# A change to a kernel

A Trainium2 kernel in raw Bass. Each change is traced through the code before it is run; then its result is given, and at the end why.

## The inputs

From the reference program:

~~~python
D_MODEL = 1024
BATCH = 1
SEQ = 512
DEPTH = 1
N_MEM = 256
XATTN_HEADS = 4
XATTN_HEAD_DIM = D_MODEL // XATTN_HEADS
D_FF = 2816
GLA_HEADS = 4
GLA_DK = 64
GLA_DV = 128
GLA_KEY_W = GLA_HEADS * GLA_DK
GLA_VAL_W = GLA_HEADS * GLA_DV
GATE_RANK = 16
GATE_TAU = 16.0
CHUNK = 64
CONV_W = 512
CONV_K = 3
D_MIX = GLA_VAL_W + CONV_W
EPS = 1e-6
IN_SPLITS = (GLA_KEY_W, GLA_KEY_W, GLA_VAL_W, GLA_VAL_W, GATE_RANK, GATE_RANK,
             CONV_W, CONV_W, CONV_W)
D_IN = sum(IN_SPLITS)
DEPTH_2 = 2
N_MIXERS = 2
N_META = 16
N_HEADS = 16
QK_NOPE_DIM = 64
QK_ROPE_DIM = 32
QK_HEAD_DIM = QK_NOPE_DIM + QK_ROPE_DIM
V_HEAD_DIM = 64
Q_LORA_RANK = 384
KV_LORA_RANK = 256
ROPE_THETA = 10000.0
Q_BLOCK = 128
POOL_WINDOWS = (2, 4, 8, 16)
N_POOL_GROUPS = len(POOL_WINDOWS)
POOL_GROUP_DIM = D_MODEL // N_POOL_GROUPS
CONV_WIDTH = 3
NORM_EPS = 1e-6
N_MLA_LAYERS = len(range(0, DEPTH_2, N_MIXERS))
N_POOL_LAYERS = DEPTH_2 - N_MLA_LAYERS
_drawn_inputs = setup_inputs
def setup_inputs(seed=0):
    out = dict(first_inputs(seed))
    for name, value in second_inputs(seed + 1).items():
        if name != "x":
            out[name + "_2"] = value
    return out
def setup_inputs(seed=0):
    import zlib
    import numpy as np
    out = dict(_drawn_inputs(seed))
    spreads = {}
    factors = {'ffn1_norm': 3.031,
     'gla_norm': 5.481,
     'conv_b': 3.444,
     'xattn_norm': 8.0,
     'mem_norm': 7.861,
     'ffn2_norm': 5.431,
     'ffn_conv_b_2': 5.291}
    for name, (base, spread) in spreads.items():
        noise = np.random.default_rng([zlib.crc32(name.encode()), seed]).standard_normal(out[name].shape)
        drawn = base * np.exp(spread * noise) if base else spread * noise
        out[name] = __import__('jax').numpy.asarray(drawn.astype(out[name].dtype))
    for name, factor in factors.items():
        out[name] = (out[name] * factor).astype(out[name].dtype)
    return out
~~~

## The kernel

This version passes the check below. Parts that the changes do not touch are left out, as marked.

~~~python
from contextlib import ExitStack
import numpy as np
import concourse.bass as bass
from concourse import mybir
F32 = mybir.dt.float32
F32R = mybir.dt.float32r
U32 = mybir.dt.uint32
ALU = mybir.AluOpType
ACT = mybir.ActivationFunctionType
AX = mybir.AxisListType
P = 128
D = 1024
KD = D // P
# ... lines 14 to 19 stand in the diff
QW = (NEAR + S3 // 2, S3 // 2)
KPAD = 5 * P
F = 2816
FT = F // P
PARTS = ((0, 8), (8, 8), (16, 6))
SEVEN_PARTS = ((0, 6), (6, 8), (14, 8))
EPS = 1e-6
MEM = 256
XH_HEADS, XHD = 4, 256
GH, GDK, GDV, CHUNK = 4, 64, 128, 64
NCH = S1 // CHUNK
MH, NOPE, ROPE, VD = 16, 64, 32, 64
QL, KVL = 384, 256
MLA_SCALE = float((NOPE + ROPE) ** -0.5)
WINDOWS = (2, 4, 8, 16)
RAW, SPLIT = 4, 2
SLOT = 8 * P
NEG = -float(2 ** 127)
LOG_EXP_SET = 6
C_ID, C_ONE, C_MF, C_MB, C_NEG, C_NEGM, C_DUP, C_ROPE, C_COR, C_RST = 0, 128, 256, 384, 512, 640, 656, 784, 1312, 1376
C_END = 1888
GROUP_ROWS = (
    (("ffn1_norm", 0, 8), ("mix_norm", 0, 8), ("xattn_norm", 0, 8), ("mem_norm", 0, 8), ("ffn2_norm", 0, 8),
     ("final_norm", None, 8), ("norm_mix_pre_2", 0, 8), ("norm_mix_pre_2", 1, 8), ("norm_mix_post_2", 0, 8),
     ("norm_mix_post_2", 1, 8), ("norm_ffn_pre_2", 0, 8), ("norm_ffn_pre_2", 1, 8), ("norm_ffn_post_2", 0, 8),
     ("norm_ffn_post_2", 1, 8), ("pool_scale_2", 0, 8), ("mla_q_norm_2", 0, 3), ("mla_kv_norm_2", 0, 2)),
    (("gate_fwd_b", 0, 2), ("gate_bwd_b", 0, 2), ("gla_norm", 0, 4), ("conv_w", (0, 0), 4), ("conv_w", (0, 1), 4),
     ("conv_w", (0, 2), 4), ("conv_b", 0, 4)),
    (("ffn_conv_w_2", (0, 0), 44), ("ffn_conv_w_2", (0, 1), 44)),
    (("ffn_conv_w_2", (0, 2), 44), ("ffn_conv_b_2", 0, 44)),
    (("ffn_conv_w_2", (1, 0), 44), ("ffn_conv_w_2", (1, 1), 44)),
    (("ffn_conv_w_2", (1, 2), 44), ("ffn_conv_b_2", 1, 44)),
)
def constant_tile():
    c = np.zeros((P, C_END), np.float32)
    p = np.arange(P)[:, None]
    f = np.arange(P)[None, :]
    c[:, C_ID:C_ID + P] = p == f
    c[:, C_ONE:C_ONE + P] = 1.0
    same = (p // CHUNK) == (f // CHUNK)
    c[:, C_MF:C_MF + P] = same & (p <= f)
    c[:, C_MB:C_MB + P] = same & (p >= f)
    c[:, C_NEG:C_NEG + P] = np.where(f > p, NEG, 0.0)
    c[:, C_NEGM:C_NEGM + META] = np.where(f[:, :META] > p, NEG, 0.0)
    c[:, C_DUP:C_DUP + P] = (p >= NOPE) & (f >= NOPE) & (p % ROPE == f % ROPE)
    half = ROPE // 2
    inv = (1.0 / (np.float32(10000.0) ** (np.arange(0, ROPE, 2, dtype=np.float32) / np.float32(ROPE)))).astype(np.float32)
    ang = inv[:, None] * np.arange(S2, dtype=np.float32)[None, :]
    cos, sin = np.cos(ang).astype(np.float32), np.sin(ang).astype(np.float32)
    c[:NOPE, C_ROPE:C_ROPE + S2] = 1.0
    c[NOPE:NOPE + ROPE, C_ROPE:C_ROPE + S2] = np.concatenate([cos, cos])
    c[NOPE + ROPE:, C_ROPE:C_ROPE + S2] = np.concatenate([-sin, sin])
    for g, w in enumerate(WINDOWS):
        t = np.arange(1, 17, dtype=np.float32)
        c[:, C_COR + 16 * g:C_COR + 16 * (g + 1)] = w / np.minimum(t, w)
    c[:, C_RST:C_RST + S1] = (np.arange(S1) % CHUNK != 0)
    return c
class Signal:
    def __init__(self, sem):
        self.sem = sem
        self.order = {}
        self.done = 0
    def declare(self, *keys):
        for k in keys:
            assert k not in self.order, k
            self.order[k] = len(self.order) + 1
    def at(self, key):
        return self.order[key]
    def inc(self, ins, key):
        self.done += 1
        assert self.order[key] == self.done, (key, self.done)
        ins.then_inc(self.sem, 1)
    def wait(self, eng, key):
        eng.wait_ge(self.sem, self.order[key])
class Unit:
    def __init__(self, kt, cols, src, form=None):
        self.kt, self.cols, self.src, self.form = kt, cols, src, form
        self.raw_cols = cols // P * (NOPE + ROPE) if form == "rotary" else cols
class Seven:
    def __init__(self, n, nt, f0, inv, index, last, x_form):
        self.n, self.nt, self.f0, self.inv, self.index = n, nt, f0, inv, index
        self.end, self.final = n + 2 * nt, nt - 1
        self.b_hi, self.b_lo, t_hi, t_lo = x_form
        self.t_hi, self.t_lo = (t[:, 0:4096].rearrange("p (f k w) -> p f k w", f=4, k=4) for t in (t_hi, t_lo))
        if last is None:
            self.prods = self.his = self.lo_pools = self.lo_dves = self.sums = self.snaps = self.outs = 0
        else:
            self.prods, self.his = last.prods + 7 * last.nt - 1, last.his + 7 * last.nt - 1
            self.lo_pools, self.lo_dves = last.lo_pools + 3 * last.nt - 1, last.lo_dves + 4 * last.nt
            self.sums, self.snaps, self.outs = last.sums + 4 * last.nt, last.snaps + 4 * last.nt - 1, last.outs + 3 * last.nt
class Loop:
    def __init__(self, count, units):
        assert len(units) == 4
        self.count, self.units = count, units
def build(nc, A, out):
    ctx = ExitStack()
    with ctx:
        program(nc, ctx, A, out)
def program(nc, ctx, A, out):
    def sb(name, shape, dt=F32, scope=ctx):
# ... lines 120 to 128 stand in the diff
    const = sb("const", [P, C_END])
    cols = sb("cols", [P, len(GROUP_ROWS), P])
    acc = sb("acc", [P, S2])
    sq = sb("sq", [P, 2, S2])
    ms = sb("ms", [P, S2 + 8])
    rn = sb("rn", [P, S2 + 8])
    post_t = sb("post_t", [P, 3, S2 + 8])
    rt, sd = post_t[:, 0, :], post_t[:, 1, :]
    fin_g = sb("fin_g", [P, KD])
    meta_t = sb("meta_t", [P, KD, META])
# ... lines 139 to 144 stand in the diff
        for g, group in enumerate(GROUP_ROWS):
            at = 0
            for nm, ix, rows in group:
                if nm == name and ix == index:
                    return cols[:, g, bass.ds(at + tile, n)] if not isinstance(tile, int) else cols[:, g, at + tile:at + tile + n]
                at += rows
        raise KeyError(name)
    start = ExitStack()
    rows = sb("rows", [P, len(GROUP_ROWS), P], scope=start)
    x_in = sb("x_in", [P, S1 // P, D], scope=start)
    meta_in = sb("meta_in", [META, D], scope=start)
# ... lines 156 to 169 stand in the diff
    st_scope = ExitStack()
    sf_hi = sb("sf_hi", [P, 4, 512], F32R, st_scope)
    sf_lo = sb("sf_lo", [P, 4, 512], F32R, st_scope)
    st_scope.close()
    mix = ExitStack()
    q_in = sb("q_in", [P, 4, S1], scope=mix)
    k_in = sb("k_in", [P, 4, S1], scope=mix)
    kst_tok = sb("kst_tok", [P, 4, 4, P], scope=mix)
    v_tok = sb("v_tok", [P, 4, GH * GDV], scope=mix)
    cu = sb("cu", [P, 4, S1 + 2], scope=mix)
    cv = sb("cv", [P, 4, S1], scope=mix)
    r_act = sb("r_act", [P, 4, S1], scope=mix)
    gate_w = sb("gate_w", [32, 512], scope=mix)
    mtmp = sb("mtmp", [P, 2, S1], scope=mix)
    dec = sb("dec", [P, 4, NCH], scope=mix)
    tot = sb("tot", [P, 4, NCH], scope=mix)
    mix_a = ExitStack()
    zz = sb("zz", [32, S1], scope=mix_a)
    t1 = sb("t1", [P, 4, S1], scope=mix_a)
    t2 = sb("t2", [P, 4, S1], scope=mix_a)
    t3 = sb("t3", [P, 4, S1], scope=mix_a)
    qs = sb("qs", [P, 2, S1], scope=mix_a)
    ks = sb("ks", [P, 2, S1], scope=mix_a)
    mix_a.close()
    mix_c = ExitStack()
    state = sb("state", [P, 4, NCH, GDV], scope=mix_c)
    att = sb("att", [P, 2, 2, S1], scope=mix_c)
    o_gla = sb("o_gla", [P, 2, S1], scope=mix_c)
    o_sq = sb("o_sq", [P, 2, S1], scope=mix_c)
    mix_c.close()
    mix.close()
    mix_o = ExitStack()
    sb("q_k_v_place", [P, 4 * 4 * S1], scope=mix_o)
    wo_hi = sb("wo_hi", [P, SLOT], F32R, mix_o)
    wo_lo = sb("wo_lo", [P, SLOT], F32R, mix_o)
    mix_o.close()
    xat = ExitStack()
    mem_in = sb("mem_in", [P, 2, D], scope=xat)
    m_hi = sb("m_hi", [P, KD, MEM], F32R, xat)
    m_lo = sb("m_lo", [P, KD, MEM], F32R, xat)
    m_acc = sb("m_acc", [P, MEM], scope=xat)
    m_sq = sb("m_sq", [P, 2, MEM], scope=xat)
    m_ms = sb("m_ms", [P, MEM + 2], scope=xat)
    m_sd = sb("m_sd", [P, MEM + 2], scope=xat)
    m_rn = sb("m_rn", [P, MEM + 2], scope=xat)
    m_rt = sb("m_rt", [P, MEM + 2], scope=xat)
    sb("xat_room", [P, 248], scope=xat)
    xk = sb("xk", [P, KD, MEM], scope=xat)
    xv = sb("xv", [P, 2, D], scope=xat)
    xq = sb("xq", [P, KD, S1], scope=xat)
    xp = sb("xp", [P, 3, MEM], scope=xat)
    xpt = sb("xpt", [P, 2, 2, S1], scope=xat)
    xst = sb("xst", [P, 16, 4], scope=xat)
    xat.close()
# ... lines 224 to 230 stand in the diff
    mla = ExitStack()
    v4 = sb("v4", [P, 2, 5, 4 * VD], scope=mla)
    r_kv = sb("r_kv", [P, KPAD], scope=mla)
# ... lines 234 to 241 stand in the diff
    k8 = sb("k8", [P, 8, S2], scope=mla)
    pr = sb("pr", [P, 2, 15 * P], scope=mla)
    pt = sb("pt", [P, 4, 5, P], scope=mla)
    mla.close()
    skew = ExitStack()
# ... lines 247 to 271 stand in the diff
    f_sum = sb("f_sum", [P, S1 // P, 4], scope=end)
    end.close()
    NT = S1 // P
    flat = lambda t: t[:, :, :].rearrange("p k s -> p (k s)")
    M_tok = flat(M)[:, 0:NT * D].rearrange("p (t d) -> p t d", t=NT)
    e_hi, e_lo = ([flat(t)[:, i * SLOT:(i + 1) * SLOT] for i in range(2)] for t in (XHI, XLO))
    gain_row = flat(sq)[:, 0:D]
    QA, QB = slice(0, QW[0]), slice(QW[0], S2)
    SQM = [flat(sq)[:, i * QW[0]:(i + 1) * QW[0]] for i in range(2)]
    ws_row = ws[:, :, :, :].rearrange("p a b s -> p (a b s)")
    SQA = [ws_row[:, i * QW[0]:(i + 1) * QW[0]] for i in range(KD - 1)] + [SQM[0]]
    SQC = [ws_row[:, i * S3:(i + 1) * S3] for i in range(4)]
    SQB = [flat(sq)[:, 2 * QW[0]:2 * QW[0] + QW[1]], flat(sq)[:, 2 * QW[0] + QW[1]:2 * S2], acc[:, 0:QW[1]],
           acc[:, QW[1]:2 * QW[1]], fin_rn[:, 0:QW[1]]]
    PS = [ctx.enter_context(nc.psum_tensor(f"PS{i}", [P, 2, 512], F32)) for i in range(4)]
    raw_loaded = [sem(f"raw_loaded{s}") for s in range(RAW)]
    hi_done = sem("hi_done")
    lo_done = sem("lo_done")
    unit_summed = sem("unit_summed")
    unit_read = sem("unit_read")
    x_hi = sem("x_hi")
    x_lo = sem("x_lo")
    sq_done = sem("sq_done")
    acc_done = sem("acc_done")
    norm_sum = sem("norm_sum")
    norm_ms = sem("norm_ms")
    norm_sd = sem("norm_sd")
    meta_hi = sem("meta_hi")
    meta_lo = sem("meta_lo")
    fin_sd = sem("fin_sd")
    silu_done = sem("silu_done")
    hid_prod = sem("hid_prod")
    hid_hi = sem("hid_hi")
    hid_lo = sem("hid_lo")
    conv_tap = sem("conv_tap")
    conv_mid = sem("conv_mid")
    conv_done = sem("conv_done")
    post_scaled = sem("post_scaled")
    post_added = sem("post_added")
    const_in = sem("const_in")
    rows_in = sem("rows_in")
    scores_masked = sem("scores_masked")
    gain_in = sem("gain_in")
    rest_in = sem("rest_in")
    x_loaded = [sem(f"x_loaded{t}") for t in range(S1 // P)]
    mem_loaded = sem("mem_loaded")
    meta_loaded = sem("meta_loaded")
    small_in = sem("small_in")
    out_done = sem("out_done")
    dve_step = sem("dve_step")
    act_step = sem("act_step")
    mla_zero = sem("mla_zero")
    x_ready = Signal(sem("x_ready"))
    x_ready_act = Signal(sem("x_ready_act"))
    cols_ready = sem("cols_ready")
    turned = Signal(sem("turned"))
    pe_mix = Signal(sem("pe_mix"))
    act_mix = Signal(sem("act_mix"))
    dve_mix = Signal(sem("dve_mix"))
    pe_x = Signal(sem("pe_x"))
    act_x = Signal(sem("act_x"))
    dve_x = Signal(sem("dve_x"))
    pe_m = Signal(sem("pe_m"))
    job_summed = Signal(sem("job_summed"))
    job_read = Signal(sem("job_read"))
    act_m = Signal(sem("act_m"))
    dve_m = Signal(sem("dve_m"))
    pe_h = Signal(sem("pe_h"))
    act_h = Signal(sem("act_h"))
    dve_h = Signal(sem("dve_h"))
    pe_q = Signal(sem("pe_q"))
    act_q = Signal(sem("act_q"))
    dve_q = Signal(sem("dve_q"))
    act_end = Signal(sem("act_end"))
    dve_end = Signal(sem("dve_end"))
    out_ready = sem("out_ready")
# ... lines 348 to 433 left out
    phase("mla", mla_units)
# ... lines 435 to 447 left out
    O_OUT = PHASE["mla"] + 6 + 3 * MH // 4
# ... lines 449 to 460 left out
    HELD.update({N_POOL + 2 + i: (t[:, 6, 0:512], t[:, 7, 0:512]) for i, t in enumerate((h_hi, h_lo))})
# ... lines 462 to 465 left out
    for name, inv, x_form in (("ffn1", 0, (XHI, XLO, flat(x2_hi), flat(x2_lo))), ("ffn2", 1, (x2_hi, x2_lo, flat(XHI), flat(XLO)))):
# ... lines 467 to 470 left out
    for z in SEVENS:
        i = 7 * z.nt % 8
        HELD[z.end] = sf_hi[:, i:i + 2, :].rearrange("p a m -> p (a m)"), sf_lo[:, i:i + 2, :].rearrange("p a m -> p (a m)")
    seven_of = {m: z for z in SEVENS for m in range(z.n, z.end)}
    after_seven = {z.end + i: z for z in SEVENS for i in range(RAW)}
# ... lines 476 to 546 left out
    def seven_lo_wait(eng, z, v, i):
        if (v, i) == (z.final, 6):
            eng.wait_ge(lo_done, 2 * z.end)
# ... lines 550 to 553 left out
    def seven_hi_wait(eng, z, v, i):
        if (v, i) == (z.final, 6):
            eng.wait_ge(hi_done, 2 * z.end)
        else:
            eng.wait_ge(st_hi, z.his + 7 * v + i + 1)
    def seven_prod_wait(eng, z, v, i):
        if (v, i) == (z.final, 6):
            eng.wait_ge(unit_summed, z.end)
# ... lines 562 to 658 left out
    def hi(m, blk):
        return XHI[:, m, 0:width(blk)]
    def lo(m, blk):
        return XLO[:, m, 0:width(blk)]
# ... lines 663 to 692 left out
    def pe_norm(pe, s, pair, blk):
        pe.wait_ge(acc_done, KD * s + KD)
        for ps, c, w in outs_of(pair, blk):
            ins = nc.tensor.matmul(ps, ones, acc[:, c:c + w], start=True, stop=True)
# ... lines 697 to 749 left out
    def dve_acc(dve, s, m, j, w):
        dve.wait_ge(sq_done, m + (KD * s + 1))
        if static(m) and m == 0:
            nc.vector.tensor_copy(acc[:, 0:w], sq[:, 0, 0:w]).then_inc(acc_done, 1)
        else:
            dve.wait_ge(acc_done, m + KD * s)
            nc.vector.tensor_tensor(acc[:, 0:w], acc[:, 0:w], sq[:, j % 2, 0:w], ALU.add).then_inc(acc_done, 1)
# ... lines 757 to 786 left out
    def gain_of(name, index):
        return lambda m: column(name, index, m)
# ... lines 789 to 869 left out
    def dve_rows(dve, link):
# ... lines 871 to 876 left out
        pre = column("norm_mix_pre_2", 0, 0, KD)
# ... lines 878 to 881 left out
        nc.vector.tensor_tensor(fin_g[:, :], column("final_norm", None, 0, KD), pre, ALU.mult).then_inc(cols_ready, 1)
# ... lines 883 to 907 left out
    def pe_row_product(m, k, t, c, start, stop):
# ... lines 909 to 911 left out
        nc.tensor.matmul(ps, h_hi[:, k, ts], s_hi[:, cs], start=start, stop=False)
        nc.tensor.matmul(ps, h_hi[:, k, ts], s_lo[:, cs], start=False, stop=False)
        return nc.tensor.matmul(ps, h_lo[:, k, ts], s_hi[:, cs], start=False, stop=stop)
# ... lines 915 to 991 left out
    def pe_ffn(pe, name, blk, inv, s, d):
        n = PHASE[name]
        def start_sum(k):
            if k == 4:
                pe.wait_ge(acc_done, KD * (S_FFN1 + 1))
                nc.tensor.matmul(PS[3][:, 1, :], ones, acc[:, 0:S1], start=True, stop=True).then_inc(norm_sum, 1)
        for pi, (f0, nt) in enumerate(SEVEN_PARTS if blk == 1 else PARTS):
# ... lines 999 to 1024 left out
            def down(it, n=n, f0=f0, nt=nt, z=z):
# ... lines 1026 to 1028 left out
                for j, k0, k1 in steps:
# ... lines 1030 to 1034 left out
                    pe_unit(pe, n + j, it, FLAT[n + j], lambda k: h_hi[:, k, 0:width(blk)],
                            lambda k: h_lo[:, k, 0:width(blk)], outs_of((n + j) % 4, blk), ready,
# ... lines 1037 to 1069 left out
    def act_seven(act, z):
# ... lines 1071 to 1095 left out
        def split(v, a):
            act.wait_ge(hid_prod, g0 + v + a)
            nc.scalar.activation(h_hi[:, v - 1 + a, 0:S1], hidden_bank(z, a), ACT.Copy).then_inc(hid_hi, 1)
        for v in range(z.nt):
            for i in range(7):
# ... lines 1101 to 1118 left out
                elif i == 1:
                    seven_prod_wait(act, z, v, 0)
                    act.wait_ge(raw_loaded[z.end % RAW], 16 * (z.end // RAW + 1))
                    for d, r, _ in hi_lo_pieces(z.end, 0, FLAT[z.end], 0):
# ... lines 1123 to 1127 left out
        act_hi(act, z.end + 1, 0, FLAT[z.end + 1])
# ... lines 1129 to 1138 left out
    def act_ffn(act, name, blk, inv, s, after):
# ... lines 1140 to 1142 left out
        for pi, (f0, nt) in enumerate(SEVEN_PARTS if blk == 1 else PARTS):
# ... lines 1144 to 1162 left out
            def up(it, n=n, pi=pi, f0=f0, count=count):
                for a in range(2):
# ... lines 1165 to 1200 left out
                    nc.scalar.activation(h_hi[:, a + 2 * it, 0:w], hid[:, 0:w], ACT.Copy).then_inc(hid_hi, 1)
# ... lines 1202 to 1241 left out
    def tap(layer, j, f):
        if j < 3:
            return column("ffn_conv_w_2", (layer, j), f)
        return column("ffn_conv_b_2", layer, f)
# ... lines 1246 to 1264 left out
    def dve_seven(dve, z):
# ... lines 1266 to 1283 left out
        def product(v, a):
            dve.wait_ge(st_out, z.outs + 3 * v + 3)
            dve.wait_ge(silu_done, g0 + v + a)
            if a and v == z.final:
                dve.wait_ge(unit_read, z.end)
# ... lines 1289 to 1292 left out
        def low(v, a):
            dve.wait_ge(hid_hi, g0 + v + a)
            nc.vector.tensor_tensor(h_lo[:, v - 1 + a, 0:S1], hidden_bank(z, a), h_hi[:, v - 1 + a, 0:S1].bitcast(F32),
# ... lines 1296 to 1353 left out
    def dve_ffn(dve, link, name, blk, inv, s, after):
# ... lines 1355 to 1364 left out
        for pi, (f0, nt) in enumerate(SEVEN_PARTS if blk == 1 else PARTS):
# ... lines 1366 to 1381 left out
            def up(it, n=n, f0=f0, pi=pi, nt=nt):
                for a in range(2):
# ... lines 1384 to 1401 left out
                    nc.vector.tensor_tensor(h_lo[:, a + 2 * it, 0:w], hid[:, 0:w], h_hi[:, a + 2 * it, 0:w].bitcast(F32),
# ... lines 1403 to 1550 left out
    def pe_mixer(pe):
# ... lines 1552 to 1559 left out
        for t in range(4):
            ins = nc.tensor.matmul(PS[pr_][:, 1, t:t + 1], acc[:, t * P:(t + 1) * P], ones[:, 0:1], start=True, stop=True)
# ... lines 1562 to 1751 left out
    def act_mixer(act):
# ... lines 1753 to 1761 left out
        gb = [column("gate_fwd_b" if i < 2 else "gate_bwd_b", 0, i % 2) for i in range(4)]
# ... lines 1763 to 1791 left out
        for j in range(4):
            hi_to(act, n + 17 + j + 2)
            dve_mix.wait(act, ("u", j))
            act_mix.inc(nc.scalar.activation(cv[:, j, :], cu[:, j, 1:S1 + 1], ACT.Identity,
                                             scale=column("conv_w", (0, 1), j), bias=column("conv_b", 0, j)), ("tap", j))
# ... lines 1797 to 1846 left out
    def dve_mixer(dve, link):
# ... lines 1848 to 1862 left out
        for i in range(4):
            dve_mix.inc(nc.vector.tensor_scalar(t2[:, i, :], SIDE[i], column("gate_fwd_b" if i < 2 else "gate_bwd_b", 0, i % 2),
# ... lines 1865 to 1933 left out
        def side_taps(j):
            act_mix.wait(dve, ("tap", j))
            link(nc.vector.scalar_tensor_tensor(cv[:, j, :], cu[:, j, 0:S1], column("conv_w", (0, 0), j), cv[:, j, :],
                                                ALU.mult, ALU.add))
            link(nc.vector.scalar_tensor_tensor(cv[:, j, :], cu[:, j, 2:S1 + 2], column("conv_w", (0, 2), j), cv[:, j, :],
# ... lines 1939 to 1968 left out
        def normed(h):
# ... lines 1970 to 1973 left out
            dve_mix.inc(nc.vector.scalar_tensor_tensor(o_gla[:, h % 2, :], PS[(n + 21 + h) % 4][:, 0, :],
                                                       column("gla_norm", 0, h), OSD[h], ALU.mult, ALU.mult), ("oread", h))
# ... lines 1976 to 2231 left out
    def act_fin_split(act, m, j):
        if static(m) and m == 0:
            act.wait_ge(cols_ready, 4)
            nc.scalar.activation(XHI[:, :, 0:META], meta_t[:, :, :], ACT.Copy).then_inc(meta_hi, 1)
        nc.scalar.activation(XHI[:, m, META:S2], xt(m, 1), ACT.Identity, scale=fin_gain(m)).then_inc(x_hi, 1)
        act_square(act, S_FIN, m, j, xt(m, 1), S1)
    def dve_fin_split(dve, m, j):
        if static(m) and m == 0:
            dve.wait_ge(meta_hi, 1)
            nc.vector.tensor_tensor(XLO[:, :, 0:META], meta_t[:, :, :], XHI[:, :, 0:META].bitcast(F32),
                                    ALU.subtract).then_inc(meta_lo, 1)
        dve.wait_ge(x_hi, m + (KD * D_MLA + 1))
        nc.vector.scalar_tensor_tensor(XLO[:, m, META:S2], xt(m, 1), fin_gain(m), XHI[:, m, META:S2].bitcast(F32), ALU.mult,
                                       ALU.subtract).then_inc(x_lo, 1)
        dve_acc(dve, S_FIN, m, j, S1)
    def act_fin(act):
        for k in range(KD):
            if k == KD // 2:
                hi_to(act, PHASE["mla"] + 2)
            act.wait_ge(acc_done, KD * S_MLA + k - 1)
            nc.scalar.activation(sq[:, k % 2, 0:S1], xt(k, 1), ACT.Square, scale=G_FIN(k)).then_inc(sq_done, 1)
        hi_to(act, PHASE["mla"] + 3)
        act.wait_ge(norm_ms, S_MLA + 1)
        act_rsqrt(act, sd[:, 0:S2], ms[:, 0:S2]).then_inc(norm_sd, 2)
    def dve_fin(dve, link):
        dve.wait_ge(norm_sum, len([x for x in range(S_FIN + 1) if x not in PE_SUMMED]))
        fin_sum = PS[(PHASE["mla"] + 2) % 4][:, 0, :]
        nc.vector.tensor_scalar(fin_ms, fin_sum, 1.0 / D, EPS, ALU.mult, ALU.add).then_inc(norm_ms, 1)
        link(nc.vector.memset(ms[:, 0:META], EPS))
        nc.vector.tensor_copy(acc[:, 0:META], meta_sq[:, :])
        dve.wait_ge(norm_ms, S_FIN + 1)
        link(nc.vector.tensor_scalar(ms[:, META:S2], fin_ms, EPS, None, ALU.mult))
        for k in range(KD):
            dve.wait_ge(sq_done, KD * S_MLA + k + 1)
            to = acc[:, META:S2]
# ... lines 2267 to 2272 left out
        nc.vector.scalar_tensor_tensor(two(ms[:, 0:S2]), psv((PHASE["mla"] + 3) % 4, 2), 1.0 / D, two(ms[:, 0:S2]), ALU.mult,
# ... lines 2274 to 2324 left out
        return JOB_BANKS[at] if at < len(JOB_BANKS) else LATE_BANK
    def job_bank(job):
        pair, c = bank_at(JOBS.index(job))
        return PS[pair][:, c, :]
    def job_ahead(job):
        at = JOBS.index(job)
        same = [i for i in range(at) if bank_at(i) == bank_at(at)]
        return JOBS[same[-1]] if same else None
    def job_wait(eng, job, n, signal, unit_signal):
        if job.last:
            eng.wait_ge(unit_signal, n + job.unit + 1)
        else:
            signal.wait(eng, (job.kind, job.at))
    SCORES_AT = {4: (2, 0), 6: (2, 1), 7: (3, 0), 9: (3, 1)}
    def scores_at(x):
        if x % (2 * NI) not in SCORES_AT:
            return None
        d, g = SCORES_AT[x % (2 * NI)]
        h = 2 * (x // (2 * NI)) + d
        return (h, g) if h < MH else None
    def pe_mla_order():
        o = [("s", h, g) for h in range(2) for g in range(2)]
        for x in range(len(SEQ)):
            o.append(("t", x))
            if scores_at(x):
                o.append(("s",) + scores_at(x))
            if x % 2 == 0 and x:
                o.append(("pv", x // 2 - 1))
        return o + [("pv", len(SEQ) // 2 - 1)]
    PROBS_AT = {0: ((1, 1),), 1: ((1, 3),), 2: ((1, 0),), 5: ((2, 4),), 6: ((2, 2), (2, 1)), 7: ((2, 3),),
                8: ((2, 0), (3, 4)), 9: ((3, 2),)}
    PROBS_FIRST = ((0, 4), (0, 2), (0, 1), (0, 3), (0, 0), (1, 4), (1, 2))
    def probs_at(x):
        return [(2 * (x // (2 * NI)) + d, j) for d, j in PROBS_AT.get(x % (2 * NI), ()) if 2 * (x // (2 * NI)) + d < MH]
    def evac_at(x):
        p, i = x // (2 * NI), x % (2 * NI)
        if i == 5:
            return (p, 1)
        if i == 2 and p:
            return (p - 1, 0)
        return None
    def act_mla_order():
        o = [("p",) + at for at in PROBS_FIRST]
        for x in range(len(SEQ)):
            o.append(("tc", x))
            o += [("p",) + at for at in probs_at(x)]
            if evac_at(x):
                o.append(("oh",) + evac_at(x))
        return o + [("oh", PAIRS - 1, 0)]
    MAXIMA_AT = {0: (1, 1), 5: (2, 0), 7: (2, 1), 8: (3, 0)}
    def maxima_at(x):
        if x % (2 * NI) not in MAXIMA_AT:
            return None
        d, g = MAXIMA_AT[x % (2 * NI)]
        h = 2 * (x // (2 * NI)) + d
        return (h, g) if h < MH else None
    SCALED_AT = {6: ((2, 4), (2, 2)), 7: ((2, 1),), 8: ((2, 3),), 9: ((2, 0), (3, 4)), 0: ((1, 2),), 1: ((1, 1),),
                 2: ((1, 3),), 3: ((1, 0),)}
    SCALED_FIRST = ((0, 4), (0, 2), (0, 1), (0, 3), (0, 0))
    def scaled_at(x):
        return [(2 * (x // (2 * NI)) + d, j) for d, j in SCALED_AT.get(x % (2 * NI), ()) if 2 * (x // (2 * NI)) + d < MH]
    def dve_mla_order():
        o = [("max", 0, j) for j in GROUPS[0] + GROUPS[1]] + [("pn",) + at for at in SCALED_FIRST]
        o += [("max", 1, j) for j in GROUPS[0]] + [("pn", 1, 4)]
        for x in range(len(SEQ)):
            if maxima_at(x):
                h, g = maxima_at(x)
                o += [("max", h, j) for j in GROUPS[g]]
            o += [("pn",) + at for at in scaled_at(x)]
            if evac_at(x):
                o.append(("ol",) + evac_at(x))
        return o + [("ol", PAIRS - 1, 0)]
    pe_m.declare("qsum", "sums", "dup", *pe_mla_order())
    act_m.declare(*[(a, t) for t in range(5) for a in ("chi", "csq")], "qsd", "kvsd", "krope", *act_mla_order())
    dve_m.declare(*[(a, t) for t in range(4) for a in ("clo", "cacc")], ("clo", 4), "qms", ("cacc", 4), "kr", "kvms", "ct",
                  "rkv",
# ... lines 2401 to 2407 stand in the diff
    flat_cq = cq[:, :, :].rearrange("p t w -> p (t w)")
    kv_ms, kv_sd = flat_cq[:, 0:S2 + 5], flat_cq[:, S2 + 6:2 * S2 + 11]
    def pe_mla(pe):
        n = PHASE["mla"]
        for j in range(6):
            if j == 0:
                pe.wait_ge(meta_lo, 1)
            if j == 2:
                pe.wait_ge(norm_ms, S_FIN + 1)
            if j == 3:
                pe.wait_ge(norm_ms, S_MLA + 1)
            def ready(k, j=j):
                if j == 0:
                    pe.wait_ge(x_lo, KD * D_MLA + k + 1)
                if j == 2 and k == 5:
                    pe_norm(pe, S_MLA, (n + 3) % 4, 2).then_inc(norm_sum, 1)
                if j == 5 and k == 2:
                    pe.wait_ge(unit_read, n + 4)
                    dve_m.wait(pe, ("cacc", 2))
                    for ps, c, w in outs_of(0, 2):
                        ins = nc.tensor.matmul(ps, ones, acc[:, c:c + w], start=True, stop=True)
                    pe_m.inc(ins, "qsum")
            pe_unit(pe, n + j, 0, FLAT[n + j], lambda k: hi(k, 2), lambda k: lo(k, 2), outs_of((n + j) % 4, 2), ready)
            if j == 0:
                pe.wait_ge(unit_read, n)
                pe_norm(pe, S_FIN, (n + 2) % 4, 1).then_inc(norm_sum, 1)
        pe.wait_ge(unit_read, n + 5)
        dve_m.wait(pe, ("cacc", 4))
        for ps, c, w in outs_of(1, 2):
            nc.tensor.matmul(ps, ones, r_kv[:, c:c + w], start=True, stop=True)
        pe.wait_ge(mla_zero, 1)
        dve_m.wait(pe, "qms")
        for j in range(5):
            ins = nc.tensor.matmul(PS[0][:, 0, j:j + 1], r_kv[:, j * P:(j + 1) * P], ones[:, 0:1], start=True, stop=True)
        pe_m.inc(ins, "sums")
        n += 6
        pe.wait_ge(unit_read, n)
        for job in FIRST_JOBS[:2]:
            pe_job(pe, n, job)
        dve_m.wait(pe, "kr")
        for ps, c, w in outs_of(3, 2):
            ins = nc.tensor.matmul(ps, const[NOPE:, C_DUP:C_DUP + P], q4[NOPE:, 1, c:c + w], start=True, stop=True)
        pe_m.inc(ins, "dup")
        dve_m.wait(pe, "kvms")
        for i, job in enumerate(FIRST_JOBS[2:], 2):
            if i == KEY_BANK:
                act_m.wait(pe, "krope")
            pe_job(pe, n, job)
        for g in range(2):
            pe_scores(pe, n, 0, g)
        for job in PRE_JOBS[:3]:
            pe_job(pe, n, job)
        for g in range(2):
            pe_scores(pe, n, 1, g)
        pe_job(pe, n, PRE_JOBS[3])
        job_wait(pe, PRE_JOBS[3], n, job_read, unit_read)
        for x in range(len(SEQ)):
            pe_turn(pe, x)
            if scores_at(x):
                pe_scores(pe, n, *scores_at(x))
            for job in JOB_AT[x]:
                pe_job(pe, n, job)
            if x % 2 == 0 and x:
                pe_values(pe, n, x // 2 - 1)
            if x in EARLY_OUT:
                pe_mla_out(pe, n + 3 * MH // 4, *EARLY_OUT[x])
        pe_values(pe, n, len(SEQ) // 2 - 1)
        n += 3 * MH // 4
        act_m.wait(pe, ("p", MH - 1, GROUPS[1][-1]))
        pe_out_half(pe, n, 1, 0, ks=range(KD - 1))
        dve_m.wait(pe, ("ol", PAIRS - 1, 0))
        pe_mla_out(pe, n, 0, range(KD - 1, KD))
        pe_h.inc(pe_out_half(pe, n, 1, 0, ks=range(KD - 1, KD)), ("oa", 1))
        for j in range(2, KD):
            if j == 3:
# ... lines 2483 to 2486 left out
        def sum_a(k):
            if k == 4:
                dve_h.wait(pe, ("aa", KD - 1))
                pe_h.inc(nc.tensor.matmul(PS[SUM_PAIR][:, 0, 0:CW], ones, acc[:, 0:CW], start=True, stop=True), "sa")
# ... lines 2491 to 2498 left out
    def pe_skewed(pe, n):
# ... lines 2500 to 2502 left out
        def sums():
            pe.wait_ge(acc_done, KD * (S_MLAP + 1))
            nc.tensor.matmul(PS[SUM_PAIR][:, 1, 0:CW], ones, acc[:, CW:S2], start=True, stop=True).then_inc(norm_sum, 1)
            dve_h.wait(pe, ("ah", KD - 1))
            pe_h.inc(nc.tensor.matmul(PS[SUM_PAIR][:, 0, 0:CW], ones, acc[:, 0:CW], start=True, stop=True), "sha")
# ... lines 2508 to 2520 left out
        def sum_b(k):
            if k == 4:
                pe.wait_ge(acc_done, KD * (S_CF0 + 1))
                nc.tensor.matmul(PS[SUM_PAIR][:, 1, 0:CW], ones, acc[:, CW:S2], start=True, stop=True).then_inc(norm_sum, 1)
# ... lines 2525 to 2541 left out
    def pe_job(pe, n, job):
# ... lines 2543 to 2555 left out
        else:
            _, a, c = job.at
            x_hi_, x_lo_, kt = (cq_hi, cq_lo, 3) if job.kind == "q" else (ckv_hi, ckv_lo, 2)
# ... lines 2559 to 2633 left out
    def act_mla(act):
        n = PHASE["mla"]
# ... lines 2636 to 2671 left out
        def upper(p, part):
            at, src = evacuated(part)
            pe_m.wait(act, ("pv", NI * p if part else NI * p + NI - 1))
            act_m.inc(nc.scalar.activation(XHI[:, p, at], src, ACT.Copy), ("oh", p, part))
# ... lines 2676 to 2691 left out
    def act_mla_out(act, n):
# ... lines 2693 to 2712 left out
        def split_a(k):
            dve_h.wait(act, ("pa", k))
            act_h.inc(nc.scalar.activation(XHI[:, k, A_HALF], X[:, k, A_HALF], ACT.Identity, scale=G_FPRE[0](k)), ("ha", k))
# ... lines 2716 to 2739 left out
        for k in range(KD):
            act.wait_ge(post_added, k + 1)
            nc.scalar.activation(XHI[:, k, B_HALF], X[:, k, B_HALF], ACT.Identity, scale=G_FPRE[0](k)).then_inc(x_hi, 1)
# ... lines 2743 to 2745 left out
    def dve_mla(dve, link):
        n = PHASE["mla"]
# ... lines 2748 to 2806 left out
        def lower(p, part):
            at, src = evacuated(part)
            act_m.wait(dve, ("oh", p, part))
            dve_m.inc(nc.vector.tensor_tensor(XLO[:, p, at], src, XHI[:, p, at].bitcast(F32), ALU.subtract), ("ol", p, part))
# ... lines 2811 to 2836 left out
    def dve_mla_out(dve, link):
        def acc_b(s, m, src):
            dve.wait_ge(sq_done, KD * s + m + 1)
            if m == 0:
                nc.vector.tensor_copy(acc[:, B_HALF], src).then_inc(acc_done, 1)
            else:
                dve.wait_ge(acc_done, KD * s + m)
                nc.vector.tensor_tensor(acc[:, B_HALF], acc[:, B_HALF], src, ALU.add).then_inc(acc_done, 1)
# ... lines 2845 to 2848 left out
        for j in range(KD):
            act_h.wait(dve, ("qa", j))
            if j == 0:
                dve_h.inc(nc.vector.tensor_copy(acc[:, A_HALF], sq[:, 0, A_HALF]), ("aa", 0))
                acc_b(S_MLAP, 0, sq[:, 0, B_HALF])
            else:
                dve_h.wait(dve, ("aa", j - 1))
                dve_h.inc(nc.vector.tensor_tensor(acc[:, A_HALF], acc[:, A_HALF], sq[:, j % 2, A_HALF], ALU.add), ("aa", j))
# ... lines 2857 to 2860 left out
        for k in range(KD + 2):
            if k < KD:
                dve_h.inc(nc.vector.tensor_tensor(post_t[:, k % 3, A_HALF], M[:, k, A_HALF], rn[:, A_HALF], ALU.mult), ("ps", k))
            if 1 <= k <= KD:
                act_h.wait(dve, ("ha", k - 1))
                dve_h.inc(nc.vector.scalar_tensor_tensor(XLO[:, k - 1, A_HALF], X[:, k - 1, A_HALF], G_FPRE[0](k - 1),
                                                         XHI[:, k - 1, A_HALF].bitcast(F32), ALU.mult, ALU.subtract), ("la", k - 1))
# ... lines 2868 to 2870 left out
            if k >= 2:
                act_h.wait(dve, ("qh", k - 2))
                if k == 2:
                    ins = nc.vector.tensor_copy(acc[:, A_HALF], sq[:, 0, A_HALF])
                else:
                    dve_h.wait(dve, ("ah", k - 3))
                    ins = nc.vector.tensor_tensor(acc[:, A_HALF], acc[:, A_HALF], sq[:, k % 2, A_HALF], ALU.add)
# ... lines 2878 to 2887 left out
        for k in range(KD + 2):
# ... lines 2889 to 2896 left out
            if k >= 2:
                dve.wait_ge(x_hi, KD * D_CF0 + k - 1)
                nc.vector.scalar_tensor_tensor(XLO[:, k - 2, B_HALF], X[:, k - 2, B_HALF], G_FPRE[0](k - 2),
                                               XHI[:, k - 2, B_HALF].bitcast(F32), ALU.mult, ALU.subtract).then_inc(x_lo, 1)
# ... lines 2901 to 2957 left out
    def pe_join_down(pe, h0):
        n, nt = N_DOWN, PARTS[-1][1]
        def half(j, c, ks=None, ready=None):
            return pe_unit(pe, n + j, 0, FLAT[n + j], lambda k: h_hi[:, k, :], lambda k: h_lo[:, k, :],
                           [(bank(down_pair(j), c), QA.stop * c, QW[c])], ready, signal=False, wait=False, ks=ks)
        def sum_a(k):
            if k == nt - 1:
                dve_q.wait(pe, ("aa", KD - 1))
                pe_q.inc(nc.tensor.matmul(bank(3, 0), ones, acc[:, QA], start=True, stop=True), "sa")
# ... lines 2967 to 2984 left out
    def pe_join(pe):
        def product(i):
# ... lines 2987 to 2989 left out
            for k in range(2):
                c0 = k * 256 + m % 2 * P
                wh, wl = s_hi[:, c0:c0 + P], s_lo[:, c0:c0 + P]
                xh, xl = XHI[:, 2 * g + k, q], XLO[:, 2 * g + k, q]
# ... lines 2994 to 3027 left out
        nc.tensor.matmul(down_sum, ones, acc[:, QB], start=True, stop=False).then_inc(acc_done, 1)
# ... lines 3029 to 3081 left out
    def act_join(act):
# ... lines 3083 to 3099 left out
        def split_a(k):
            dve_q.wait(act, ("pa", k))
            act_q.inc(high(XHI[:, k, QA], X[:, k, QA], G_PRE[1](k)), ("ha", k))
        def square_a(k):
            act_q.inc(square(SQA[k], X[:, k, QA]), ("qa", k))
        def evict(i):
# ... lines 3106 to 3110 left out
            ins = high(M[:, m, q], product_bank(i), column("pool_scale_2", 0, m))
# ... lines 3112 to 3115 left out
        def post_b(k):
            act.wait_ge(post_added, KD + k + 1)
            high(XHI[:, k, QB], X[:, k, QB], G_PRE[1](k)).then_inc(x_hi, 1)
# ... lines 3119 to 3194 left out
    def dve_join(dve, link, n_down):
# ... lines 3196 to 3208 left out
        def acc_a(j):
            act_q.wait(dve, ("qm", j))
            if j == 0:
                ins = nc.vector.tensor_copy(acc[:, QA], SQM[0])
            else:
                dve_q.wait(dve, ("aa", j - 1))
                ins = nc.vector.tensor_tensor(acc[:, QA], acc[:, QA], SQM[j % 2], ALU.add)
# ... lines 3216 to 3220 left out
        def post_a(k):
# ... lines 3222 to 3224 left out
            if k >= 1:
                act_q.wait(dve, ("ha", k - 1))
                dve_q.inc(nc.vector.scalar_tensor_tensor(XLO[:, k - 1, QA], X[:, k - 1, QA], G_PRE[1](k - 1),
                                                         XHI[:, k - 1, QA].bitcast(F32), ALU.mult, ALU.subtract), ("la", k - 1))
# ... lines 3229 to 3231 left out
        def acc_b(j):
            dve.wait_ge(sq_done, KD * S_CF0P + j + 1)
            if j == 0:
                ins = nc.vector.tensor_copy(acc[:, QB], SQM[0][:, 0:QW[1]])
            else:
                dve.wait_ge(acc_done, KD * S_CF0P + j)
                ins = nc.vector.tensor_tensor(acc[:, QB], acc[:, QB], SQM[j % 2][:, 0:QW[1]], ALU.add)
# ... lines 3239 to 3250 left out
        def low_b(k):
            dve.wait_ge(x_hi, KD * D_POOL + k + 1)
            nc.vector.scalar_tensor_tensor(XLO[:, k, QB], X[:, k, QB], G_PRE[1](k), XHI[:, k, QB].bitcast(F32), ALU.mult,
# ... lines 3254 to 3356 left out
        front = C_ONE + P
        sp.dma_start(const[:, 0:front], A["const"][:, 0:front]).then_inc(const_in, 16)
        for t in range(S1 // P):
            sp.dma_start(x_in[:, t, :], A["x"][0, t * P:(t + 1) * P, :]).then_inc(x_loaded[t], 16)
        def step(sp, n, it, u):
            sp_unit(sp, n, it, u)
            if static(it) and n == PHASE["cffn1"] + 24:
                sp.wait_ge(acc_done, KD * (S_CF1 + 1))
                sp.dma_start(gain_row, A["norm_ffn_post_2"][1].partition_broadcast(P)).then_inc(gain_row_in, 16)
            if static(it) and n == RAW - 1:
                for to, v in ROW_LOADS[ACT_ROWS:]:
                    sp.dma_start(to, v).then_inc(rows_in, 16)
                sp.dma_start(const[:, front:], A["const"][:, front:]).then_inc(rest_in, 16)
        for _ in walk(sp, step):
            pass
        for t in range(NT - 1):
            sp.wait_ge(out_ready, 2 * t + 2)
            sp.dma_start(out[0, t * P:(t + 1) * P, :], out_tok[:, t, :]).then_inc(out_done, 16)
        for c in range(2):
            sp.wait_ge(out_ready, 2 * NT - 1 + c)
            sp.dma_start(out[0, (NT - 1) * P:, c * 512:(c + 1) * 512], out_tok[:, NT - 1, c * 512:(c + 1) * 512]).then_inc(out_done, 16)
        sp.wait_ge(out_done, 16 * (NT + 1))
    @block.gpsimd
    def _(pool):
        def step(pool, n, it, u):
            pool_unit(pool, n, it, u)
            if static(it) and n == PHASE["mla"] + 1:
                pool_zero(pool)
        for _ in walk(pool, step):
            pass
    @block.scalar
    def _(act):
        act_start(act)
        act_ffn(act, "ffn1", 1, 0, S_FFN1, lambda m, j: (act_split(act, D_MIX, m, j, 1, G_MIX),
                                                         act_square(act, S_MIX, m, j, xt(m, 1), S1)))
        act_mixer(act)
        act_xat(act)
        act_ffn(act, "ffn2", 1, 1, S_FFN2, lambda m, j: act_fin_split(act, m, j))
        act_fin(act)
        act_mla(act)
        act_ffn(act, "cffn0", 2, 2, S_CF0, None)
        act_join(act)
        act_ffn(act, "cffn1", 3, 3, S_CF1, None)
        act_out(act)
    @block.tensor
    def _(pe):
        pe_start(pe)
        pe_ffn(pe, "ffn1", 1, 0, S_FFN1, D_FFN1)
        pe_mixer(pe)
        pe_xat(pe)
        pe_ffn(pe, "ffn2", 1, 1, S_FFN2, D_FFN2)
        pe_mla(pe)
        pe_ffn(pe, "cffn0", 2, 2, S_CF0, D_CF0)
        pe_join(pe)
        pe_ffn(pe, "cffn1", 3, 3, S_CF1, D_CF1)
    @block.vector
    def _(dve):
        link = step_link(dve, dve_step)
        dve_start(dve)
        dve_ffn(dve, link, "ffn1", 1, 0, S_FFN1, lambda m, j: (dve_split(dve, D_MIX, m, 1, G_MIX),
                                                               dve_acc(dve, S_MIX, m, j, S1)))
        dve_mixer(dve, link)
        dve_xat(dve, link)
        dve_ffn(dve, link, "ffn2", 1, 1, S_FFN2, lambda m, j: dve_fin_split(dve, m, j))
        dve_fin(dve, link)
        dve_mla(dve, link)
        dve_ffn(dve, link, "cffn0", 2, 2, S_CF0, None)
        dve_ffn(dve, link, "cffn1", 3, 3, S_CF1, None)
        dve_out(dve, link)
INPUTS = ("x", "mem", "ffn1_norm", "ffn1_w_gate", "ffn1_w_up", "ffn1_w_down", "mix_norm", "w_in", "gate_fwd_w", "gate_fwd_b",
          "gate_bwd_w", "gate_bwd_b", "gla_norm", "conv_w", "conv_b", "w_out", "xattn_norm", "mem_norm", "xattn_w_q",
          "xattn_w_kv", "xattn_w_o", "ffn2_norm", "ffn2_w_gate", "ffn2_w_up", "ffn2_w_down", "final_norm", "meta_tokens_2",
          "norm_mix_pre_2", "norm_mix_post_2", "norm_ffn_pre_2", "norm_ffn_post_2", "mla_w_dqkv_2", "mla_q_norm_2", "mla_w_uq_2",
          "mla_kv_norm_2", "mla_w_ukv_2", "mla_w_o_2", "pool_w_group_2", "pool_scale_2", "ffn_w_up_2", "ffn_conv_w_2",
          "ffn_conv_b_2", "ffn_w_down_2")
# ... lines 3432 to 3438 stand in the diff
        arrays["in_" + name] = a
        views[name] = nc.dram_tensor("in_" + name, a.shape, mybir.dt.from_np(a.dtype), kind="ExternalInput").ap()
    out = nc.dram_tensor("out_0", (1, S1, D), F32, kind="ExternalOutput").ap()
    build(nc, views, out)
    r = run_bass_kernel_spmd(nc, [arrays], core_ids=[0])
    return r.results[0]["out_0"]
~~~

## The check

Each version is built for the chip and then run in the instruction-level simulator with its race detector on. The run must end, and the outputs must be finite and agree with the reference within bounds. A version can fail by a data race, a semaphore race, a deadlock, NaN or inf, wrong values, a read of memory that it has not written, or a refusal by the build. The simulator fills memory that was never written with NaN and refuses most reads of bytes that still belong to an earlier tile.

## Change 1, to the kernel above

~~~diff
--- before.py
+++ after.py
@@ -14,6 +14,7 @@
 S1 = 512
 META = 16
 S2 = S1 + META
+ROW = 576
 NEAR = META - 4
 S3 = S2 - NEAR
 CW = S2 // 2
@@ -120,9 +121,10 @@
         return scope.enter_context(nc.sbuf_tensor(name, shape, dt))
     def sem(name):
         return ctx.enter_context(nc.semaphore(name))
+    sb("line_room", [P, 32])
     X = sb("X", [P, KD, S2])
-    XHI = sb("XHI", [P, KD, S2], F32R)
-    XLO = sb("XLO", [P, KD, S2], F32R)
+    XHI = sb("XHI", [P, KD, ROW], F32R)
+    XLO = sb("XLO", [P, KD, ROW], F32R)
     raw = sb("raw", [P, RAW, SLOT])
     w_hi = sb("w_hi", [P, SPLIT, SLOT], F32R)
     w_lo = sb("w_lo", [P, SPLIT, SLOT], F32R)
@@ -139,6 +141,7 @@
     meta_sq = sb("meta_sq", [P, META])
     fin_ms = post_t[:, 2, 0:S1]
     fin_rn = sb("fin_rn", [P, S1])
+    sb("line_room_after", [P, 32])
     ident = const[:, C_ID:C_ID + P]
     ones = const[:, C_ONE:C_ONE + P]
     def column(name, index, tile, n=1):
@@ -156,14 +159,15 @@
     start.close()
     ffn_scope = ExitStack()
     M = sb("M", [P, KD, S2], scope=ffn_scope)
-    h_hi = sb("h_hi", [P, 8, S2], F32R, ffn_scope)
-    h_lo = sb("h_lo", [P, 8, S2], F32R, ffn_scope)
+    h_hi = sb("h_hi", [P, 8, ROW], F32R, ffn_scope)
+    h_lo = sb("h_lo", [P, 8, ROW], F32R, ffn_scope)
     g_buf = sb("g_buf", [P, S2 + 2], scope=ffn_scope)
     u_buf = sb("u_buf", [P, S2 + 2], scope=ffn_scope)
     g_conv = sb("g_conv", [P, S2], scope=ffn_scope)
     u_conv = sb("u_conv", [P, S2], scope=ffn_scope)
     g_act = sb("g_act", [P, S2], scope=ffn_scope)
     hid = sb("hid", [P, S2], scope=ffn_scope)
+    sb("x2_room", [P, 16], scope=ffn_scope)
     x2_hi = sb("x2_hi", [P, KD, S1], F32R, ffn_scope)
     x2_lo = sb("x2_lo", [P, KD, S1], F32R, ffn_scope)
     ffn_scope.close()
@@ -224,7 +228,7 @@
     xat_o = ExitStack()
     o_hi = sb("o_hi", [P, KD, S1], F32R, xat_o)
     o_lo = sb("o_lo", [P, KD, S1], F32R, xat_o)
-    sb("xat_o_room", [P, 4120], scope=xat_o)
+    sb("xat_o_room", [P, 4160], scope=xat_o)
     xo_hi = sb("xo_hi", [P, SLOT], F32R, xat_o)
     xo_lo = sb("xo_lo", [P, SLOT], F32R, xat_o)
     xat_o.close()
@@ -234,8 +238,9 @@
     ct = sb("ct", [P, S2], scope=mla)
     mst = sb("mst", [P, 16, 5, 3], scope=mla)
     cq = sb("cq", [P, 3, S2], scope=mla)
-    cq_hi = sb("cq_hi", [P, 3, S2], F32R, mla)
-    cq_lo = sb("cq_lo", [P, 3, S2], F32R, mla)
+    sb("cq_room", [P, 16], scope=mla)
+    cq_hi = sb("cq_hi", [P, 3, ROW], F32R, mla)
+    cq_lo = sb("cq_lo", [P, 3, ROW], F32R, mla)
     ckv_hi = sb("ckv_hi", [P, 2, KPAD], F32R, mla)
     ckv_lo = sb("ckv_lo", [P, 2, KPAD], F32R, mla)
     q4 = sb("q4", [P, 4, S2], scope=mla)
@@ -247,25 +252,27 @@
     sb("M_place_skew", [P, KD, S2], scope=skew)
     so_hi = sb("so_hi", [P, 6, SLOT], F32R, skew)
     so_lo = sb("so_lo", [P, 6, SLOT], F32R, skew)
+    sb("skew_room", [P, 640], scope=skew)
     sc_hi = sb("sc_hi", [P, 4, SLOT], F32R, skew)
     sc_lo = sb("sc_lo", [P, 4, SLOT], F32R, skew)
     skew.close()
     pool_scope = ExitStack()
     sb("M_place_pool", [P, KD, S2], scope=pool_scope)
     pa = sb("pa", [P, KD, S2 + 16], scope=pool_scope)
+    sb("pool_room", [P, 256], scope=pool_scope)
     ws = sb("ws", [P, 2, 2, S2], scope=pool_scope)
     pool_scope.close()
     join = ExitStack()
     sb("M_place_join", [P, KD, S2], scope=join)
-    sb("h_place_join", [P, 16 * S2], scope=join)
+    sb("h_place_join", [P, 16 * ROW], scope=join)
     dc = sb("dc", [P, 2, 2, 6 * P], F32R, join)
-    sb("conv_rest_join", [P, 120], scope=join)
+    sb("conv_rest_join", [P, 128], scope=join)
     dx = sb("dx", [P, 5, 2, 6 * P], F32R, join)
     join.close()
     end = ExitStack()
     sb("M_place_end", [P, KD, S2], scope=end)
-    sb("h_place_end", [P, 16 * S2], scope=end)
-    sb("conv_place_end", [P, 2 * (S2 + 2) + 4 * S2 + 8], scope=end)
+    sb("h_place_end", [P, 16 * ROW], scope=end)
+    sb("conv_place_end", [P, 2 * (S2 + 2) + 4 * S2 + 24], scope=end)
     out_tok = sb("out_tok", [P, S1 // P, D], scope=end)
     f_sq = sb("f_sq", [P, 2, D], scope=end)
     f_gain = sb("f_gain", [P, 2, D], scope=end)
@@ -2401,7 +2408,7 @@
                   *dve_mla_order())
     def latent(t):
         if t < 3:
-            return cq_hi[:, t, :], cq_lo[:, t, :], column("mla_q_norm_2", 0, t), acc, t
+            return cq_hi[:, t, 0:S2], cq_lo[:, t, 0:S2], column("mla_q_norm_2", 0, t), acc, t
         return ckv_hi[:, t - 3, 0:S2], ckv_lo[:, t - 3, 0:S2], column("mla_kv_norm_2", 0, t - 3), r_kv, t - 3
     def two(ap):
         return ap.rearrange("p (c w) -> p c w", c=2)
@@ -3432,7 +3439,7 @@
 def kernel(**inputs):
     import concourse.bacc as bacc
     from concourse.bass_utils import run_bass_kernel_spmd
-    nc = bacc.Bacc("TRN2", target_bir_lowering=False, num_devices=1)
+    nc = bacc.Bacc("TRN2", target_bir_lowering=False, num_devices=1, dynamic_dma_scratch_size=8192)
     arrays, views = {}, {}
     for name in INPUTS + ("const",):
         a = constant_tile() if name == "const" else np.ascontiguousarray(inputs[name])
~~~

### Trace

1. Hunks in order.
 - `ROW = 576` is added beside `S2 = 528`.
 - `line_room` (32 words) goes before `X`; `XHI` and `XLO` rows grow to 576.
 - `line_room_after` (32 words) follows `fin_rn`.
 - `h_hi` and `h_lo` rows grow to 576; `x2_room` (16 words) goes before `x2_hi`.
 - `xat_o_room` grows from 4120 to 4160, moving `xo_hi` and `xo_lo`.
 - `cq_room` is added; `cq_hi` and `cq_lo` rows grow to 576.
 - `skew_room` (640) goes before `sc_hi`; `pool_room` (256) goes before `ws`.
 - `h_place_join`, `conv_rest_join`, `h_place_end` and `conv_place_end` are resized.
 - `latent` slices `0:S2`.
 - `Bacc` gets `dynamic_dma_scratch_size=8192`.
 No semaphore, PSUM bank or instruction order changes.

2. Does it fit? Words per partition, with sizes rounded to 8 words. Permanent: 32 + 4224 + 2·4608 + 4096 + 2·2048 + 1888 + 768 + 528 + 1056 + 536 + 536 + 1608 + 8 + 128 + 16 + 512 + 32 = 29280. The `ffn_scope` adds 4224 + 9216 + 2·536 + 4·528 + 16 + 8192 = 24832, giving 54112 words = 216448 bytes. `end` adds 24848, giving 216512 bytes. `skew` adds 4224 + 12288 + 640 + 8192 = 25344, giving 54624 words = 218496 bytes. The Trainium skill's SBUF page gives 224 KiB active less a descriptor scratch of 16 KiB by default. With 8 KiB of scratch, about 221,000 bytes remain. The largest scope has about 2,500 bytes to spare. With the old scratch it would have been over, so the last hunk is needed.

3. Does the smaller scratch starve a DMA? The Trainium skill's DMA page ties the rings to SWDGE, that is, DMAs issued from GpSimd. The printed loads and stores are issued by `sp`, and the printed `pool` block calls `pool_unit` and `pool_zero`. Those bodies are left out; no printed line issues a GpSimd DMA.

4. Do full-row operands pick up the 48 unwritten pad words? `hi` and `lo` slice `0:width(blk)`. `XHI[:, :, 0:META]`, `META:S2`, `A_HALF`, `QA` and `QB` all end by 528. `latent` would have handed out 576 columns, but now hands out `cq_hi[:, t, 0:S2]`. `pe_join_down` passes `h_hi[:, k, :]` whole, with an output triple `(bank, QA.stop * c, QW[c])`. QW is (12 + 258, 258) = (270, 258), so the named columns are 0:270 and 270:528. The slicing inside `pe_unit` is left out, but its triples carry start and width. The pads are not reached by these slices.

5. Do flattened views survive? `e_hi` takes 2·1024 words of `flat(XHI)`, and `Seven` takes `t[:, 0:4096]`; 4608 words cover both. These reuse the buffer as plain storage, so the same words are written and read whatever the row width. The HELD tiles are `t[:, 6, 0:512]` and `t[:, 7, 0:512]`, inside a 576-word row.

6. Does `conv_place_end` still put `out_tok` on `x2_hi`? 2·530 + 4·528 + 24 = 3196, rounded to 3200; the ffn side is 3184 + 16 = 3200. They coincide. For `join`, 3072 + 128 = 3200 puts `dx` at offset 4224 + 9216 + 3200 = 16640, exactly `x2_hi`, and `dc` at 13440, exactly `g_buf`. Neither touches live `h`.

7. Does moving `sc` break its overlap with `dx`? Old: `sc_hi` at 16512 and `dx` at 15864, 1536 words per slot. New: `sc_hi` at 17152 and `dx` at 16640. `dx[0]` is 16640..18176 and meets `sc_hi[0]` only, as before. `dx[1]` meets slots 1 and 2 (before: 0, 1, 2); `dx[2]` meets 2 and 3 as before; `dx[3]` meets `sc_lo` 0 and 1 (before also `sc_hi[3]`); `dx[4]` meets `sc_lo` 1 and 2 as before. Every new overlap is a subset of an old one. `sc_hi` also clears the conv buffers, which now end at 16624; without the room it would start at 16512, inside `hid`.

8. Does `so` meet new MLA buffers? `so_lo` begins at 10368. New `ckv_lo` is 10304..11584, `q4` 11584..13696, `k8` 13696..17920. `so_lo[1]` (11392..12416) now meets the tail of `ckv_lo` as well as `q4`; `so_lo[3]` now meets the end of `q4` as well as `k8`. In `pe_mla` the jobs that read `ckv` precede the scores that read `q4` and `k8`, so a wait that releases `q4` covers `ckv`. The releasing waits are left out.

9. Pool: `pa` covers 4224..8576, and `ws` starts at 8832, the start of `h_lo`. `ws` covers `h_lo` rows 0 to 3 (before: 0 to 4). `h_hi[:, 6]` at 7680 and `h_hi[:, 7]` at 8256 meet `pa` rows 6 and 7 (before: 5 to 7). `h_lo[:, 6]` at 12288 is past `ws`'s end at 10944. Nothing new is met.

10. `xo`: offsets in `xat` put `xk` at 8216, `xv` at 10264, `xq` at 12312..16408. Old `xo_hi` started at 8192 + 4120 = 12312, exactly on `xq`, and the pair ended at 14360, the end of `xq` row 3. New, `xo_hi` is 12352..13376 and `xo_lo` 13376..14400. The last 40 words of `xo_lo` therefore reach `xq[:, 4, 0:40]`, the first tile of head 2. Is that still read when `xo_lo` is split? If the split is ordered after every score, nothing changes; if it is ordered only after those of heads 0 and 1, it is a race. The wait is left out, so this stays open as the sharpest risk.

11. Mixer and start-up: `gate_w` at 14344..14856 now lies on `u_buf` and `g_conv` rather than `u_conv` and `g_act`. This is likely no tighter than before. `meta_in` meets `h_hi` rows 1 and 2, where it met 1 to 3. ffn2's first part uses rows 0 to 5 of `h_lo`, ending at 8832 + 2880 + 512 = 12224, below `xo_hi`.

12. Weighing: sizes fit, slices are consistent, and the place-holders line up slot for slot. The riskiest new access is `xo_lo` over 40 words of `xq` row 4, with a race as the failure if its hidden waits, earlier ones included, do not cover head 2's scores. No printed line shows such an early write. The line that closes the riskiest full-row read is `cq_hi[:, t, 0:S2]`. The forecast is a pass, with a data race as the main alternative.

Verdict before the run: it passes the check (chance of passing: 76 in 100).

### Result

The version passed the check. It also gave the right result on a Trainium2 chip.

## Why change 1 passed

A near version failed with a data race:

~~~text
RaceCondition: Single-core race (core 0)
WRITE(hid) without proper synchronization with prior op READ(sc_hi) which is PE instruction #8005, but this WRITE is only synchronized with PE instructions through #7916.
Prior Instruction I-16465 :  PE Matmult out=[dt.float32@PS3_set+512:[[1024, 128], [1, 264]]] in=[dt.float32r@XLO_set+264:[[4608, 128], [1, 264]], dt.float32r@sc_hi_set:[[4096, 128], [1, 128]]] start_tensor_calc=False stop_tensor_calc=False tile_size=(128, 128) tile_position=(0, 0) 
[cut]
~~~

From that version to this one:

~~~diff
--- before.py
+++ after.py
@@ -253,4 +253,5 @@
     so_hi = sb("so_hi", [P, 6, SLOT], F32R, skew)
     so_lo = sb("so_lo", [P, 6, SLOT], F32R, skew)
+    sb("skew_room", [P, 640], scope=skew)
     sc_hi = sb("sc_hi", [P, 4, SLOT], F32R, skew)
     sc_lo = sb("sc_lo", [P, 4, SLOT], F32R, skew)
~~~

The widened rows move the convolution buffers up. With `ROW = 576`, `h_hi` and `h_lo` take 4608 words each, so within the scope `hid` occupies words 16096 to 16624 (previously 15328 to 15856).

The skew buffers do not move with them. `M_place_skew` and the two `so` tiles end at 4224 + 12288 = 16512. In the near version `sc_hi` therefore begins inside the last 112 words of `hid`.

The message names that pair. PE instruction #8005 reads `sc_hi` from its start, 128 columns (16512 to 16640), while the WRITE of `hid` is synchronized only through PE #7916. The old layout had no such overlap, since `hid` ended at 15856, so no wait had to order the pair.

`sb("skew_room", [P, 640], scope=skew)` puts `sc_hi` at 17152. That is past `hid` and also past the start of `x2_hi` at 16640. The two versions differ only in this line, so it removes the race by placement, not by a wait.

The rule comes from the message: a write to bytes that an earlier read on another engine used must be synchronized with that read. The Trainium skill likewise says that engines run in parallel and synchronize only through semaphores. The `so_lo` tiles still overlap the convolution buffers, as they did before. Their waits are not printed, and the checker found no race there.

The trace in hindsight. The forecast was right. Step 7 decided it: it placed `sc_hi` at 17152 and said that without the room it "would start at 16512, inside `hid`", which is the near version's race. Its offsets and those of steps 2, 6, 9, 10 and 11 recount correctly.

Step 8's "the jobs that read `ckv` precede the scores" is unsupported: `PRE_JOBS[:3]` and `JOB_AT[x]` jobs are issued after head 0's scores, and their kinds are left out. Step 8 also did not list `sc_hi[0]`, which now meets `pr` (from 17920) as well as `k8`. Step 7 did not check `so_lo[5]` against `g_act`, now at 15568. Step 9's "Nothing new is met" is false pair by pair: `h_hi[:, 6, 0:512]` (7680..8192) now meets `pa` row 7 (from 8032), where before it ended at 7904 and met only rows 5 and 6; the checker found no race there.

Steps 3, 8 and 10 rested on left-out lines. The result settles step 10's doubt: the 40 words of `xo_lo` over `xq` raised no race.

To carry over. When a row is widened in one of several scopes that share the same bytes, recompute the start and end of every tile in the other scopes, and look for pairs that now overlap but did not before, because no existing wait need order them.
